# A change to a kernel

A Trainium2 kernel in raw Bass. Each change is traced through the code before it is run; then its result is given, and at the end why.

## The inputs

From the reference program:

~~~python
D_MODEL = 1024
BATCH = 1
SEQ = 256
DEPTH = 1
DEC_BATCH = 8
DEC_SEQ = 1
PAST_LEN = 2048
PAGE_SIZE = 128
D_CONV = D_MODEL
CONV_W = 3
D_SSM = D_MODEL
SSM_H = 16
SSM_GROUPS = D_SSM // SSM_H
STATE_N = 64
DT_MIN = 0.001
DT_MAX = 0.1
N_EXPERTS = 64
TOP_K = 8
N_ROUTE_GROUPS = 8
TOPK_GROUPS = 4
D_EXPERT = 256
D_SHARED = 256
ROUTED_SCALE = 2.5
LN_EPS = 1e-5
ALPHA = (2.0 * DEPTH) ** 0.25
BETA = (8.0 * DEPTH) ** -0.25
D_IN = 3 * D_CONV + D_SSM + 2 * D_MODEL
kernel_name = "hybrid_shortconv_s5_moe_decode_step"
F32 = jnp.float32
~~~

The reference program's inputs, by name, type and shape:

~~~text
x_prompt: float32 [1, 256, 1024]
x_sample: float32 [8, 1, 1024]
state_conv: float32 [1, 8, 2, 1024]
state_ssm_re: float32 [1, 8, 64, 64]
state_ssm_im: float32 [1, 8, 64, 64]
w_in: float32 [1, 1024, 6144]
b_in: float32 [1, 6144]
conv_w: float32 [1, 3, 1024]
w_conv_out: float32 [1, 1024, 1024]
a_re: float32 [1, 64, 64]
a_im: float32 [1, 64, 64]
log_dt: float32 [1, 64]
ssm_b_re: float32 [1, 64, 64, 16]
ssm_b_im: float32 [1, 64, 64, 16]
ssm_c_re: float32 [1, 64, 16, 64]
ssm_c_im: float32 [1, 64, 16, 64]
ssm_d: float32 [1, 1024]
w_glu: float32 [1, 1024, 1024]
b_glu: float32 [1, 1024]
w_ssm_out: float32 [1, 1024, 1024]
w_o: float32 [1, 1024, 1024]
ln1_g: float32 [1, 1024]
ln1_b: float32 [1, 1024]
w_router: float32 [1, 1024, 64]
router_bias: float32 [1, 64]
w_gate: float32 [1, 64, 1024, 256]
w_up: float32 [1, 64, 1024, 256]
w_down: float32 [1, 64, 256, 1024]
ws_gate: float32 [1, 1024, 256]
ws_up: float32 [1, 1024, 256]
ws_down: float32 [1, 256, 1024]
ln2_g: float32 [1, 1024]
ln2_b: float32 [1, 1024]
~~~

## The kernel

This version passes the check below. Parts that the changes do not touch are left out, as marked.

~~~python
from contextlib import ExitStack
import numpy as np
import concourse.bass as bass
from concourse import mybir
ALU = mybir.AluOpType
ACT = mybir.ActivationFunctionType
AX = mybir.AxisListType
F32 = mybir.dt.float32
I32 = mybir.dt.int32
BF16 = mybir.dt.bfloat16
P = 128
D = 1024
KC = D // P
LP = 256
NS = 8
T = LP + NS
G, H, N = 64, 16, 64
NT = G * N // P
# ... lines 19 to 23 left out
HC = KC // 2
E = 64
F = 256
FC = F // P
TOPK, RG, TOPG = 8, 8, 4
# ... lines 29 to 32 left out
TC = 3
# ... lines 34 to 43 left out
V_BIN = 0
# ... lines 45 to 60 left out
        self.eng, self.sem, self.n = eng, sem, 0
# ... lines 62 to 67 left out
def build(nc, x_t, w_front, vecs, b_sm, c_sm, h0, conv_state, w_router, w_gu, w_dn,
          o_y, o_conv_p, o_conv_s, o_ssm_p, o_ssm_s):
    with ExitStack() as ctx:
        def sb(name, shape, dt=F32):
            return ctx.enter_context(nc.sbuf_tensor(name, shape, dt))
        def sem(name):
            return ctx.enter_context(nc.semaphore(name))
        def carve(flat, *shapes):
            at, out = 0, []
            for shape in shapes:
                n = int(np.prod(shape))
                names = "abcd"[:len(shape)]
                v = flat[:, at:at + n].rearrange(f"p ({' '.join(names)}) -> p {' '.join(names)}", **{m: k for m, k in zip(names, shape)})
                out.append(v)
                at += n
            assert at <= flat.shape[1], (at, flat.shape)
            return out
        SL = 64
        SLOTS = 4
# ... lines 87 to 89 left out
        SUM_BANKS = (1, 7, 4, 5)
        SUMS = len(SUM_BANKS)
        MEAN_BANK, SQUARE_BANK = (4, 2), (7, 6)
        SHARED_BANKS = (7, 4, 5, 1)
        LAST_BANKS = (3, 6, 1, 7, 0, 5, 4, 3)
        vec = sb("vec", [P, NV])
        ident = sb("ident", [P, P])
        ones = sb("ones", [P, P])
# ... lines 98 to 101 left out
        sml = sb("sml", [P, 24, NT])
# ... lines 103 to 105 left out
        xT = sb("xT", [P, KC, T])
# ... lines 107 to 111 left out
        low = sb("low", [P, 6 * D])
        high = sb("high", [P, 2 * NT * T + 4096 + 2 * NT * SEG + NT * ROW + 2 * NT * 32 + 2 * NT * NS])
        b_in_sm, bb, bT = carve(low[:], (2, NT, 32), (2, NT, 32), (2, KC, P))
        prod_odd, = carve(low[:], (2, 4, UNIT * LP))
        gab, gbb = carve(low[:], (KC, T), (KC, T))
        xt, prod, cosT, sinT, decay, cS, h0s = carve(
            high[:], (2, NSEG, NT, ROW), (2, 4, UNIT * LP), (NT, SEG), (NT, SEG), (NT, ROW), (2, NT, 32), (2, NT, NS))
        x_rows, xg, dn_6, y_flat = carve(low[:], (D,), (KC, P), (FC, D), (2 * D,))
        y_terms, = carve(y_flat.bitcast(BF16)[:, 0:3 * D], (3, D))
        _, hT = carve(sml[:].rearrange("p a t -> p (a t)"), (64,), (FC, T))
        sil, wts = carve(mu[:].rearrange("p a t -> p (a t)"), (FC, T), (TC, E))
        hT_sl, h_sl, sil_sl = carve(mu[:].rearrange("p a t -> p (a t)"), (FC, 2 * SL), (F,), (F,))
        gu_ring, dn_ring, y_rest, _, gu_4 = carve(high[:], (SLOTS, KC, 2 * F), (SLOTS, FC, D), (D,), (64,), (KC, 2 * F))
        wr = y_rest[:, 0:KC * E].rearrange("p (k e) -> p k e", k=KC)
        xrow = [y_flat[:, 0:D], y_flat[:, D:2 * D], y_rest]
        scores, rt = carve(xg.rearrange("p k s -> p (k s)"), (TC, E), (4, TC, E))
        top8, cmp, before, scores_t = carve(x_rows, (TC, RG, 8), (TC, RG, RG), (RG, RG), (2 * P,))
        gu_5, = carve(ring[:].rearrange("p s k m -> p (s k m)"), (KC, 2 * F))
        dn_4, = carve(bgb[:].rearrange("p k t -> p (k t)"), (FC, D))
        dn_5, = carve(us[:].rearrange("p k t -> p (k t)"), (FC, D))
        dn_7, = carve(xcb[:].rearrange("p k t -> p (k t)"), (FC, D))
        SLOT_PAIRS = ((4, 5), (0, 1), (2, 3))
        DOWN_PAIRS = ((4, 5), (0, 1), (2, 3), (7, 5), (0, 1), (2, 3))
        gu = [gu_ring[:, i] for i in range(SLOTS)] + [gu_4, gu_5]
        dn = [dn_ring[:, i] for i in range(SLOTS)] + [dn_4, dn_5, dn_6, dn_7]
        val_flat, pos, s_flat, iota, pk_flat, small, group, token_no, sw_flat = carve(
            xT[:].rearrange("p k t -> p (k t)"), (TC * E * 3,), (TC, E), (2 * TC * SL,), (2, SL), (TC * E // 2,), (64,), (3, TC, RG), (T,), (T,))
        val, = carve(val_flat.bitcast(BF16), (TC, E, 2, 3))
        S, = carve(s_flat.bitcast(BF16), (2, TC, 2 * SL))
        sw, = carve(sw_flat.bitcast(BF16), (2, T))
        pk, = carve(pk_flat.bitcast(BF16), (TC, E))
# ... lines 143 to 152 stand in the diff
        router_bias = sml[:, 23, 0:1]
        psum = ctx.enter_context(nc.psum_tensor("banks", [P, 8, 512], F32))
        Y_BANK = (4, 5)
        X_BANKS = (psum[:, 0:2], psum[:, 2:4], psum[:, 4:6])
        scores_in = psum[:].rearrange("p b f -> p (b f)")[:, 6 * 512 - E:6 * 512 - E + TC * E].rearrange("p (c e) -> p c e", c=TC)
        s_vec, s_b, s_c, s_h0, s_cst = (sem(n) for n in ("vec_loaded", "b_loaded", "c_loaded", "h0_loaded", "cst_loaded"))
# ... lines 159 to 162 left out
        bank_free = [sem(f"bank{i}_free") for i in range(2)]
# ... lines 164 to 172 left out
        dve_own = sem("dve_own")
# ... lines 174 to 195 left out
        centered = sem("centered")
        squared = sem("squared")
        stat_out = sem("stat_out")
# ... lines 199 to 230 left out
        selected = sem("selected")
# ... lines 232 to 238 left out
        hx_ready = sem("hx_ready")
        dn_done = sem("dn_done")
        gain_ready = sem("gain_ready")
        first_term = sem("first_term_ready")
        rest_ready = sem("rest_ready")
        second_term = sem("second_term_ready")
# ... lines 245 to 254 stand in the diff
        numbers_ready = sem("token_numbers_ready")
        sw_ready = sem("sw_ready")
        combined = sem("combined")
        added = sem("added")
        y_ready = sem("y_ready")
        stored = sem("stored")
# ... lines 261 to 272 left out
        with nc.Block() as block:
            PER_TURN = 6
            TURNS = (PAIRS - 2) // PER_TURN
            MORE = (6, 5, 5, 6)
            MOST = TURNS + sum(MORE)
            assert 2 + PER_TURN * TURNS == PAIRS and len(MORE) == T // SL
# ... lines 279 to 285 stand in the diff
                    part = slice(KC // X_PARTS * i, KC // X_PARTS * (i + 1))
                    sp.dma_start(xT[:, part], x_t[:, part]).then_inc(x_in[i], 16)
                    sp.dma_start(ring[:, 0, part], w_front[0, :, P * part.start:P * part.stop]).then_inc(x_in[i], 16)
                    if i == 0:
                        sp.dma_start(vec[:], vecs).then_inc(s_vec, 16)
                for h in range(2):
                    sp.dma_start(ring[:, 1, HC * h:HC * h + HC], w_front[1, :, P * HC * h:P * HC * (h + 1)]).then_inc(second_strip[h], 16)
# ... lines 293 to 298 left out
                def load_gu(s, w, halves=range(2)):
                    for h in halves:
                        sp.dma_start(gu[s][:, HC * h:HC * h + HC], w[:, HC * 2 * F * h:HC * 2 * F * (h + 1)]).then_inc(gu_in[s][h], 16)
                parts = [("gu", 2, 0), ("dn", 2, 0), ("gu", 3, 1), ("dn", 3, 1), ("gu", 0, 4), ("dn", 4, 2), ("gu", 4, 2), ("dn", 5, 3), ("gu", E, 3), ("dn", E, 6)]
                for n in range(RING, STRIPS):
# ... lines 304 to 310 left out
                    if n == GLU + 2:
                        sp.wait_ge(fin_ready, 4)
                        sp.dma_start(o_ssm_p, sml[:, 18:20]).then_inc(ssm_stored, 16)
# ... lines 314 to 316 left out
                    if n > GLU + 2 and n % 2 == 0 and parts:
# ... lines 318 to 322 left out
                        else:
                            sp.dma_start(dn[s], w_dn[e]).then_inc(dn_in[s], 16)
                sp.wait_ge(strips_done, STRIPS)
                load_gu(5, w_gu[1])
                sp.dma_start(dn[4], w_dn[0]).then_inc(dn_in[4], 16)
                sp.wait_ge(stat_out, 2)
                sp.dma_start(dn[5], w_dn[1]).then_inc(dn_in[5], 16)
                sp.wait_ge(x1_scaled, KC)
                sp.dma_start(dn[7], w_dn[6]).then_inc(dn_in[7], 16)
# ... lines 332 to 337 left out
                sp.wait_ge(shared_gu, 2 * FC)
                load_gu(3, w_gu[5], [1])
                def refill(it, slots, downs, experts):
                    for h, through in enumerate((gu_mid, gu_done)):
                        sp.wait_ge(through, it + 1)
                        for s, e in zip(slots, experts):
                            sp.dma_start(gu[s][:, HC * h:HC * h + HC], w_gu[bass.ds(e, 1), :, HC * 2 * F * h:HC * 2 * F * (h + 1)].rearrange("o p f -> (o p) f")).then_inc(gu_in[s][h], 16)
                    sp.wait_ge(dn_done, it + 1)
                    for s, e in zip(downs, experts):
                        if s is not None:
                            sp.dma_start(dn[s], w_dn[bass.ds(e, 1)].rearrange("o p f -> (o p) f")).then_inc(dn_in[s], 16)
                sp.wait_ge(lists_ready, 1)
                refills = sp.value_load(rounds[0:1, 1:2], min_val=TURNS - 1, max_val=MOST - 1)
                for it in range(5):
                    refill(it, SLOT_PAIRS[it % 3], DOWN_PAIRS[(it + 3) % 6] if it else (None, 5), [2 * it + 6, 2 * it + 7])
                with sp.Fori(0, refills) as q:
                    for k in range(5, 5 + PER_TURN):
                        refill(q * PER_TURN + k, SLOT_PAIRS[k % 3], DOWN_PAIRS[(k + 3) % 6], [(q * (2 * PER_TURN) + (2 * k + 6 + j)) % E for j in range(2)])
# ... lines 356 to 362 left out
            def _(pool):
                st = Steps(pool, pool_own)
                st.did(pool.memset(ones[:], 1.0))
                st.did(pool.memset(ones16[:], 1.0))
                st.settle()
                pool.affine_select(out=ident[:], in_=ones[:], pattern=[[-1, P]], compare_op=ALU.is_equal,
                                   fill=0.0, base=0, channel_multiplier=1).then_inc(ident_ready, 1)
                pool.affine_select(out=tri[:], in_=ones[:], pattern=[[1, P]], compare_op=ALU.is_gt,
# ... lines 371 to 385 left out
                pool.affine_select(out=before, in_=ones[:, 0:RG * RG].rearrange("p (g h) -> p g h", g=RG), pattern=[[1, RG], [-1, RG]],
# ... lines 387 to 405 left out
                    gather(u)
                turns = n_turns(pool)
                def gather_next(it, u):
                    pool.wait_ge(idx_ready, it + 3)
                    pool.wait_ge(turned, it + 2)
                    gather(u)
# ... lines 412 to 417 stand in the diff
                act.activation(tri16[:], tri[:], ACT.Copy).then_inc(tri_ready, 1)
                act.wait_ge(angles_ready, 1)
                act.activation(sml[:, 8:10], sml[:, 8:10], ACT.Sin).then_inc(sines_ready, 1)
                act.wait_ge(s_vec, 16)
                def projected(n, out, func):
                    act.wait_ge(strips_done, n + 1)
                    act.activation(out[:, n % KC], psum[:, 6 + n % 2, 0:T], func,
                                   bias=vec[:, V_BIN + n:V_BIN + n + 1]).then_inc(bank_free[n % 2], 1)
                for n in range(US, TURN_AT):
                    projected(n, us, ACT.Identity)
                act.wait_ge(bt_turned, 1)
                for r in range(2):
                    act.activation(bT[:, r].rearrange("p (a c) s -> p a (c s)", a=2), psum[:, 2 * r:2 * r + 2, :], ACT.Copy).then_inc(bt_ready, 1)
                for n in range(TURN_AT, CG):
                    projected(n, us, ACT.Identity)
                for n in range(CG, XC):
                    projected(n, cgb, ACT.Identity)
                for n in range(XC, BG):
                    projected(n, xcb, ACT.Identity)
                for n in range(BG, GA):
                    projected(n, bgb, ACT.Identity)
# ... lines 439 to 446 left out
                for n in range(CONV - 1, GLU):
                    if n >= CONV:
                        act.wait_ge(strips_done, n + 1)
                        act.activation(bgb[:, n % KC], psum[:, 6 + n % 2, 0:T], ACT.Copy).then_inc(bank_free[n % 2], 1)
                    for c in range(KC):
                        if GELU_AFTER[c] == n:
                            gelu(c)
                for n in range(GLU, SSM):
                    act.wait_ge(strips_done, n + 1)
# ... lines 456 to 461 stand in the diff
                    act.wait_ge(var_ready, nth + 1)
                    act.activation(mu[:, 1], mu[:, 0], ACT.Abs_reciprocal_sqrt).then_inc(std_ready, 1)
                squares(0, r_)
                act.activation(sml[0:1, 22, 0:1], ones[0:1, 0:1], ACT.Sigmoid)
                act.wait_ge(bias_out, 1)
                act.activation(router_bias, psum[:, 1, 0:1], ACT.Copy).then_inc(bias_ready, 1)
# ... lines 468 to 470 left out
                act.activation(scores_t[:, 0:HT], logits_t, ACT.Sigmoid, bias=router_bias).then_inc(scores_ready, 1)
                for n in range(KC):
                    act.wait_ge(x1_scaled, n + 1)
                    act.activation(x1[:, n], x1[:, n], ACT.Identity, bias=vec[:, V_LN + KC + n:V_LN + KC + n + 1]).then_inc(x1_ready, 1)
                for c in range(TC):
                    act.wait_ge(xrow_turned, c + 1)
                    act.activation(xrow[c][0:tok[c]], psum[0:tok[c], 2 * (c % 2):2 * (c % 2) + 2].rearrange("p b f -> p (b f)"), ACT.Copy).then_inc(xrow_ready, 1)
                act.wait_ge(picks_ready, 1)
                act.activation(x_rows.rearrange("p (k m) -> p k m", m=P), ones[:].rearrange("p (o m) -> p o m", o=1).broadcast_to([P, KC, P]),
                               ACT.Copy, scale=0.0).then_inc(gathers_cleared, 1)
                turns = n_turns(act)
                def rows_in(it):
                    act.wait_ge(turned, it)
                    act.activation(xg.rearrange("p (b k) s -> p b (k s)", b=2), psum[:, 2:4], ACT.Copy).then_inc(xg_ready, 1)
                rows_in(1)
                for f in range(FC):
                    act.wait_ge(shared_gu, f + 1)
                    act.activation(sil[:, f], psum[:, SHARED_BANKS[f], 0:T], ACT.Silu).then_inc(shared_silu, 1)
                act.wait_ge(shared_gu, 2 * FC)
                act.wait_ge(x1_ready, KC)
                for n in range(KC):
                    act.activation(acc[:, n], x1[:, n], ACT.Copy, scale=ALPHA).then_inc(acc_ready, 1)
                def visit(it, u, first=False, last=False):
                    act.wait_ge(gu_done, it + 1)
                    if first:
                        act.wait_ge(shared_h, FC)
                    else:
                        act.wait_ge(hx_ready, it)
                    act.activation(sil_sl, psum[:, GU_BANK, 0:F], ACT.Silu).then_inc(silu_done, 1)
                    act.wait_ge(h_turned, it + 1)
                    act.activation(hT_sl.rearrange("p f s -> p (f s)"), psum[:, GU_BANK, 0:FC * 2 * SL], ACT.Copy).then_inc(hT_ready, 1)
                    if not last:
# ... lines 503 to 511 stand in the diff
                    act.activation(y_terms[:, 0], psum[:, 4:6].rearrange("p b f -> p (b f)"), ACT.Copy, scale=gain[:, u]).then_inc(first_term, 1)
                    act.wait_ge(rest_ready, it + 1)
                    act.activation(y_terms[:, 1], y_rest, ACT.Copy).then_inc(second_term, 1)
                visit(0, 0, first=True)
                with act.Fori(0, turns) as q:
                    for k in range(1, 1 + PER_TURN):
                        visit(q * PER_TURN + k, k % 2)
                visit(turns * PER_TURN + 1, 1, last=True)
                squares(1, acc)
                for n in range(KC):
                    act.wait_ge(y_scaled, n + 1)
                    act.activation(x1[:, n], x1[:, n], ACT.Identity, bias=vec[:, V_LN + 3 * KC + n:V_LN + 3 * KC + n + 1]).then_inc(y_ready, 1)
            @block.vector
            def _(dve):
                st = Steps(dve, dve_own)
                def do(ins):
                    st.did(ins)
                    st.settle()
                V = vec
                a_re, a_im, ldt = (V[:, c:c + NT] for c in (V_ARE, V_AIM, V_LDT))
                S_ = [sml[:, i] for i in range(24)]
# ... lines 533 to 592 left out
                while m < SEG:
# ... lines 594 to 608 left out
                    vc, vs, wc, ws = wc, ws, (S_[16] if wc is S_[14] else S_[14]), (S_[17] if ws is S_[15] else S_[15])
# ... lines 610 to 624 left out
                def turned_back(c, r):
                    for j in range(2):
                        k = 2 * c + j
                        at = slice(UNIT * k, UNIT * k + UNIT)
                        ct, sn = over_segments(cosT, k), over_segments(sinT, k)
                        nth = 4 * c + 2 * r + j
                        banks = X_BANKS[nth % 3]
# ... lines 632 to 634 left out
                        dve.wait_ge(bx_ready, nth + 1)
                        dve.tensor_tensor(half_prod(k, with_cos), by_segments(banks[:, :, 0:LP]), ct, ALU.mult)
                        last = dve.tensor_tensor(half_prod(k, with_sin), by_segments(banks[:, :, 0:LP]), sn, ALU.mult)
                        if r == 1:
                            last.then_inc(demod_done, 1)
# ... lines 640 to 736 left out
                for n in range(OUT, STRIPS):
                    dve.wait_ge(strips_done, n + 1)
                    dve.scalar_tensor_tensor(xcb[:, n % KC], xT[:, n % KC], ALPHA, psum[:, 6 + n % 2, 0:T], ALU.mult, ALU.add).then_inc(bank_free[n % 2], 1)
                for b in range(2):
                    dve.wait_ge(bank_free[b], STRIPS // 2)
                def center(nth, src, n):
                    dve.wait_ge(stat_out, 2 * nth + 1)
                    dve.scalar_tensor_tensor(src[:, n], psum[:, MEAN_BANK[nth], 0:T], -1.0 / D, src[:, n], ALU.mult, ALU.add).then_inc(centered, 1)
                def deviation(nth):
                    dve.wait_ge(centered, KC * (nth + 1))
                    dve.wait_ge(stat_out, 2 * nth + 2)
                    do(dve.tensor_scalar(mu[:, 0], psum[:, SQUARE_BANK[nth], 0:T], 1.0 / D, EPS, ALU.mult, ALU.add))
                    dve.sem_inc(var_ready, 1)
                    dve.wait_ge(std_ready, nth + 1)
# ... lines 751 to 764 left out
                for n in range(KC):
                    center(0, r_, n)
# ... lines 767 to 769 left out
                for half, tokens in enumerate((slice(0, HT), slice(P, T))):
                    rows = slice(E * half, E * half + E)
# ... lines 772 to 786 left out
                earlier = before.rearrange("p (o g) h -> p o g h", o=1).broadcast_to([P, TC, RG, RG])
                do(dve.tensor_tensor(cmp, other, me, ALU.is_equal))
                do(dve.tensor_tensor(cmp, cmp, earlier, ALU.mult))
                do(dve.tensor_reduce(cnt, cmp, AX.X, ALU.add))
                do(dve.tensor_tensor(cmp, other, me, ALU.is_gt))
                do(dve.tensor_reduce(rank, cmp, AX.X, ALU.add))
# ... lines 793 to 811 left out
                do(dve.tensor_reduce(cm, psum[:, 6, TC * E:TC * E + E], AX.X, ALU.max))
                def select(u, pair, nth):
# ... lines 814 to 817 left out
                    dve.wait_ge(select_ready, nth)
                    dve.tensor_scalar(p2, p2, -float(SL), None, ALU.add).then_inc(shifted, 1)
                def number(u, base):
                    dve.wait_ge(dve_idx, base + 2)
                    dve.tensor_scalar(dest[:, u], meta[:, u, 1:2], 0.0, BIG, ALU.is_equal, ALU.mult).then_inc(dve_idx, 1)
                    dve.wait_ge(dve_idx, base + 3)
                    dve.scalar_tensor_tensor(idx[:, u:u + 1], meta[:, u, 1:2], -1.0, dest[:, u], ALU.add, ALU.add).then_inc(idx_ready, 1)
                def indices(u, base):
                    for j in range(2):
                        h = slice(SL * j, SL * j + SL)
                        dve.tensor_reduce(meta[h, u], psum[h, 6, 6 * j:6 * j + 6].rearrange("p (q v) -> p q v", q=2), AX.X, ALU.add).then_inc(dve_idx, 1)
# ... lines 829 to 831 left out
                for u in range(2):
                    dve.wait_ge(selected, u + 1)
                    for j in range(2):
                        h = slice(SL * j, SL * j + SL)
                        dve.tensor_reduce(meta[h, u, 1:2], psum[h, 6, 3 * j:3 * j + 3], AX.X, ALU.add).then_inc(dve_idx, 1)
                    number(u, 3 * u)
                for i, more in enumerate(MORE):
                    st.did(dve.tensor_scalar(over[:, i:i + 1], cm, float(SL * (i + 1)), float(more), ALU.is_gt, ALU.mult))
                st.settle()
                do(dve.tensor_reduce(cm, over, AX.X, ALU.add))
# ... lines 842 to 844 left out
                do(dve.tensor_reduce(total, wts, AX.X, ALU.add))
# ... lines 846 to 853 left out
                for u in range(2):
                    dve.wait_ge(weights_out, u + 1)
                    for j in range(2):
                        h = slice(SL * j, SL * j + SL)
                        dve.tensor_reduce(meta[h, u, 0:1], psum[h, 6, 3 * j:3 * j + 3], AX.X, ALU.add).then_inc(weights_read, 1)
                for f in range(FC):
                    dve.wait_ge(shared_silu, f + 1)
                    dve.wait_ge(shared_gu, FC + f + 1)
                    dve.tensor_tensor(hT[:, f], sil[:, f], psum[:, SHARED_BANKS[FC + f], 0:T], ALU.mult).then_inc(shared_h, 1)
                turns = n_turns(dve)
                dve.wait_ge(numbers_ready, 1)
                dve.wait_ge(weights_read, 4)
                def add(n, first, bank):
# ... lines 867 to 872 stand in the diff
                    if not last:
# ... lines 874 to 879 stand in the diff
                            add(n, before, SUM_BANKS[n % SUMS])
                    dve.wait_ge(silu_done, it + 1)
                    dve.tensor_tensor(h_sl, sil_sl, psum[:, GU_BANK, F:2 * F], ALU.mult).then_inc(hx_ready, 1)
                    if before is not None:
                        for n in range(2, KC):
                            add(n, before, SUM_BANKS[n % SUMS])
                    if not last:
                        dve.wait_ge(selected, it + 3)
                        dve.wait_ge(turned, it + 1)
                        dve.wait_ge(sw_ready, it + 1)
                        dve.wait_ge(gain_ready, it + 1)
                        indices(u, it * 3 + 6)
                    if last:
                        return
                    dve.wait_ge(first_term, it + 1)
                    dve.scalar_tensor_tensor(y_rest, psum[:, 4:6].rearrange("p b f -> p (b f)"), gain[:, u], y_terms[:, 0], ALU.mult, ALU.subtract).then_inc(rest_ready, 1)
                    dve.wait_ge(rest_ready, it + 1)
                    dve.wait_ge(second_term, it + 1)
                    dve.tensor_tensor(y_terms[:, 2], y_rest, y_terms[:, 1], ALU.subtract).then_inc(y_split, 1)
                visit(0, 0)
                dve.wait_ge(acc_ready, KC)
                dve.sem_inc(added, 1)
                with dve.Fori(0, turns) as q:
                    for k in range(1, 1 + PER_TURN):
                        visit(q * PER_TURN + k, k % 2, before=q * (PER_TURN * KC) + KC * (k - 1))
# ... lines 905 to 924 stand in the diff
            @block.tensor
            def _(pe):
                def strip(n, rhs, rhs_ready=None, between=None):
                    if n >= 2:
                        pe.wait_ge(slot_loaded[n % RING], 16 * (n // RING + (0 if n % RING < 2 else 1)))
                        pe.wait_ge(bank_free[n % 2], n // 2)
                    for k in range(KC):
                        if rhs_ready is not None:
# ... lines 933 to 935 left out
                        if n == 1 and k % HC == 0:
                            pe.wait_ge(second_strip[k // HC], 16)
# ... lines 938 to 940 left out
                        if between is not None:
                            between(k)
                def state_inputs(c, r):
                    nth = 4 * c + 2 * r
                    if r == 0:
                        pe.wait_ge(bank_free[c % 2], c // 2 + 1)
                    if nth > 1:
                        pe.wait_ge(bx_used, nth - 1)
                    for i in range(PB):
                        rows = slice(32 * i, 32 * i + 32)
                        ins = pe.matmul(X_BANKS[(nth + i // UNIT) % 3][:, i % UNIT, 0:T], bT[rows, r, c, :], us[rows, c, :], start=True, stop=True)
# ... lines 952 to 962 left out
                def keep_warm(n, bank):
                    for _ in range(n):
                        pe.matmul(psum[:, bank, 0:P], ident[:], ident[:], start=True, stop=True)
                pe.wait_ge(ident_ready, 1)
                keep_warm(9, 0)
                for n in range(US, CG):
# ... lines 969 to 975 left out
                    strip(n, xT)
                for n in range(CG, GLU):
                    def inputs_between(k, n=n):
                        if k % HC == HC - 1:
                            state_inputs(n - X_FROM, k // HC)
# ... lines 981 to 986 left out
                    strip(n, xT if n < CONV else xcb, between=inputs_between if X_FROM <= n < X_FROM + KC else None)
                    if n in Y_AFTER:
                        outputs(Y_AFTER.index(n))
# ... lines 990 to 993 left out
                def column_sum(k, src, bank):
                    return pe.matmul(psum[:, bank, 0:T], ones[:], src[:, k], start=(k == 0), stop=(k == KC - 1))
                def sum_residual(k):
                    pe.wait_ge(bank_free[(OUT + k) % 2], (OUT + k) // 2 + 1)
                    return column_sum(k, r_, MEAN_BANK[0])
# ... lines 999 to 1002 left out
                sum_residual(KC - 1).then_inc(stat_out, 1)
                def sum_squares(nth):
                    for k in range(KC):
                        pe.wait_ge(squared, nth * KC + k + 1)
                        ins = column_sum(k, sq, SQUARE_BANK[nth])
                    ins.then_inc(stat_out, 1)
                pe.wait_ge(router_loaded, 16)
                for k in range(KC):
                    for half in range(2):
                        ins = pe.matmul(psum[E * half:E * half + E, 1, 0:1], wr[:, k], vec[:, V_LN + KC + k:V_LN + KC + k + 1], start=(k == 0), stop=(k == KC - 1))
                ins.then_inc(bias_out, 1)
                sum_squares(0)
                pe.wait_ge(gained, KC)
                for k in range(KC):
                    for half, tokens in enumerate((slice(0, HT), slice(P, T))):
                        ins = pe.matmul(psum[E * half:E * half + E, 0, 0:HT], wr_g[:, k], r_[:, k, tokens], start=(k == 0), stop=(k == KC - 1))
                ins.then_inc(logits_ready, 1)
                def turn_scores():
                    pe.wait_ge(scores_ready, 1)
                    for c, (half, at) in enumerate(((0, 0), (1, 0), (1, P))):
                        rows = slice(E * half, E * half + E)
# ... lines 1024 to 1044 left out
                shared_in(1, 0, HC)
# ... lines 1046 to 1059 left out
                def select(u, pair):
                    for c in range(TC):
                        ins = pe.matmul(psum[:, 6, 0:12], S[:, u, c], val[:, c, bass.ds(pair * 2, 2)].rearrange("p e q v -> p (e q v)"), start=(c == 0), stop=(c == TC - 1))
                    ins.then_inc(selected, 1)
# ... lines 1064 to 1067 left out
                shared_in(2, 0, HC)
                pe.wait_ge(select_ready, 1)
                select_part(0, 1, selected)
                pe.wait_ge(xrow_ready, TC)
                shared_in(3, 0, HC).then_inc(shared_mid, 1)
                pe.wait_ge(select_ready, 2)
                pe.wait_ge(idx_ready, 1)
                select_part(1, 1, selected)
                shared_in(1, HC, KC)
                shared_in(2, HC, KC)
# ... lines 1078 to 1081 left out
                select_part(0, 0, weights_out)
                shared_in(3, HC, KC)
                pe.wait_ge(weights_read, 2)
                select_part(1, 0, weights_out)
                turns = n_turns(pe)
                def combine_chunk(n, u, bank, shared=False):
# ... lines 1088 to 1106 stand in the diff
                            if k % HC == 0:
                                pe.wait_ge(gu_in[slots[j]][k // HC], loaded + (16 if slots[j] == 3 else 0))
                            ins = pe.matmul(psum[SL * j:SL * j + SL, GU_BANK, :], xg[:, k, SL * j:SL * j + SL], gu[slots[j]][:, k],
                                            start=(k == 0), stop=(k == KC - 1))
                        if k == HC - 1:
                            ins.then_inc(gu_mid, 1)
                    ins.then_inc(gu_done, 1)
# ... lines 1114 to 1119 stand in the diff
                        ins = pe.transpose(psum[:, GU_BANK, f * P:f * P + P], h_sl[:, f * P:f * P + P], ident[:])
                    ins.then_inc(h_turned, 1)
                    if gathers is not None:
                        pe.wait_ge(gathered[1 - u], gathers)
                        turn()
                        pe.wait_ge(select_ready, it + 3)
                        pe.wait_ge(idx_ready, it + 2)
                        pe.wait_ge(weights_read, 4)
                        select(u, (it + 2) % PAIRS)
# ... lines 1129 to 1135 stand in the diff
                    if before is not None:
                        pe.wait_ge(added, before + (KC + 1))
                    for h in range(2):
                        for f in range(FC):
                            for j in range(2):
                                ins = pe.matmul(psum[SL * j:SL * j + SL, 4 + h, :], hT_sl[:, f, SL * j:SL * j + SL],
                                                dn[downs[j]][:, f, h * 512:h * 512 + 512], start=(f == 0), stop=(f == FC - 1))
                        if gathers is None:
                            ins.then_inc(last_dn, 1)
                    if gathers is not None:
                        ins.then_inc(dn_done, 1)
# ... lines 1147 to 1181 stand in the diff
           ln1_g, ln1_b, w_router, router_bias, w_gate, w_up, w_down,
           ws_gate, ws_up, ws_down, ln2_g, ln2_b):
    import concourse.bacc as bacc
    from concourse.bass_utils import run_bass_kernel_spmd
    def a(x):
        return np.asarray(x)
# ... lines 1188 to 1199 left out
    bin_ = chunks(a(b_in)[0].reshape(6, D)[order])
# ... lines 1201 to 1207 left out
    for r, (b, c) in enumerate(((ssm_b_re, ssm_c_re), (ssm_b_im, ssm_c_im))):
# ... lines 1209 to 1218 left out
    def experts_out(w, n):
        return a(w).reshape(n, FC, P, D).transpose(0, 2, 1, 3).reshape(n, P, FC * D)
# ... lines 1221 to 1242 left out
    y = res["o_y"].transpose(2, 1, 0).reshape(T, D)
    conv_p = res["o_conv_p"].transpose(2, 1, 0).reshape(1, 1, 2, D)
    conv_s = res["o_conv_s"].transpose(3, 2, 1, 0).reshape(1, NS, 2, D)
# ... lines 1246 to 1248 left out
    return (c(y[:LP].reshape(1, LP, D)), c(y[LP:].reshape(NS, 1, D)), c(conv_p), c(ssm_p[0]), c(ssm_p[1]),
            c(conv_s), c(ssm_s[0]), c(ssm_s[1]))
~~~

## The check

Each version is built for the chip and then run in the instruction-level simulator with its race detector on. The run must end, and the outputs must be finite and agree with the reference within bounds. A version can fail by a data race, a semaphore race, a deadlock, NaN or inf, wrong values, a read of memory that it has not written, or a refusal by the build. The simulator fills memory that was never written with NaN and refuses most reads of bytes that still belong to an earlier tile. The race detector takes semaphore waits and drains, with what follows from them, as order. Queue order serves between TensorE's matmuls and transposes, except in the row-tile case below; on another engine it does not order a compute instruction's write after an earlier compute instruction's read, whatever the distance. It also counts as data races, when nothing orders them, two engines on one PSUM bank and 32-partition quadrant, reads included; two matmuls from different row tiles of one tiling mode into one bank and quadrant; and two Pool instructions in which different Q7 cores both read or both write the same 16 partitions, the cores being counted from each operand's start partition. A wait on an engine's compute instruction covers its earlier compute instructions. Most reads of SBUF or PSUM bytes last written under another tensor's name are refused, padding included.

## Change 1, to the kernel above

~~~diff
--- before.py
+++ after.py
@@ -143,10 +143,12 @@
         wr_g = y_flat[:, D:D + KC * E].rearrange("p (k e) -> p k e", k=KC)
         HT = T - P
         logits_t = y_flat[:, D + KC * E:D + KC * E + HT]
-        sw_last, channel_sum, sw_sums = carve(xT[:].rearrange("p k t -> p (k t)"), (T,), (T,), (2, T))
-        meta, dest, gain, row_sum = carve(sml[:].rearrange("p a t -> p (a t)"), (2, 2), (2, 1), (2, 1), (2, 1))
+        sw_last, channel_sum, both_sums = carve(xT[:].rearrange("p k t -> p (k t)"), (T,), (T,), (T,))
+        four_sums, two_sums = carve(gu_4.rearrange("p k f -> p (k f)"), (HC, T), (2, T))
+        meta, dest, gain, row_sum, gain_sum, mean_gain, row_bias = carve(sml[:].rearrange("p a t -> p (a t)"), (2, 2), (2, 1), (2, 1), (2, 1), (1,), (1,), (1,))
         r_, x1, sq = xcb[:], cgb[:], us[:]
         acc = x1
+        POOL_SQUARES = 6
         tok = [P, P, NS]
         x_dram = nc.dram_tensor("x_rows_dram", [T, D], F32, kind="Internal").ap()
         tokid = small[:, 0:TC]
@@ -245,10 +247,12 @@
         y_split = sem("y_split")
         last_dn = sem("last_dn_half_done")
         last_rows = sem("last_rows_ready")
-        shared_first = sem("shared_first_chunk_done")
-        shared_added = sem("shared_first_chunk_added")
         channels_summed = sem("channels_summed")
-        rows_summed = sem("rows_summed")
+        rows_summed = sem("last_but_one_rows_summed")
+        rows_read = sem("last_but_one_rows_read")
+        sum_centered = sem("sum_centered")
+        row_means = sem("last_row_means_ready")
+        last_squares_summed = sem("last_squares_summed")
         rows_moved = sem("rows_moved")
         h_turned = sem("h_turned")
         hT_ready = sem("hT_ready")
@@ -279,7 +283,8 @@
             def n_turns(eng):
                 eng.wait_ge(lists_ready, 1)
                 return eng.value_load(rounds[0:1, 0:1], min_val=TURNS, max_val=MOST)
-            HALVES = [slice(D // 2 * h, D // 2 * (h + 1)) for h in range(2)]
+            QUARTERS = 4
+            SHARED_AT = (None, (0, 1), (2,), (3,), (4,), (5,), (6, 7))
             @block.sync
             def _(sp):
                 for i in range(X_PARTS):
@@ -412,6 +417,20 @@
                 with pool.Fori(0, turns) as q:
                     for k in range(PER_TURN):
                         gather_next(q * PER_TURN + k, k % 2)
+                last = pool.snap(turns * (PER_TURN * KC) + 1)
+                pool.wait_ge(added, last)
+                chosen = pool.snap(turns * PER_TURN + 3)
+                pool.wait_ge(selected, chosen)
+                pool.tensor_tensor(four_sums, acc[:, 0:HC], acc[:, HC:KC], ALU.add).then_inc(channels_summed, 1)
+                pool.wait_ge(channels_summed, 1)
+                pool.tensor_tensor(two_sums, four_sums[:, 0:2], four_sums[:, 2:4], ALU.add).then_inc(channels_summed, 1)
+                pool.wait_ge(channels_summed, 2)
+                pool.tensor_tensor(channel_sum, two_sums[:, 0], two_sums[:, 1], ALU.add).then_inc(channels_summed, 1)
+                for k in range(1, POOL_SQUARES):
+                    pool.wait_ge(squared, KC + k + 1)
+                    if k > 1:
+                        pool.wait_ge(last_squares_summed, k - 1)
+                    pool.tensor_tensor(sq[:, 0], sq[:, 0], sq[:, k], ALU.add).then_inc(last_squares_summed, 1)
             @block.scalar
             def _(act):
                 act.wait_ge(before_ready, 1)
@@ -456,6 +475,8 @@
                     act.activation(xcb[:, n % KC], psum[:, 6 + n % 2, 0:T], ACT.Sigmoid,
                                    bias=vec[:, V_BGLU + n % KC:V_BGLU + n % KC + 1]).then_inc(bank_free[n % 2], 1)
                 def squares(nth, src):
+                    if nth:
+                        act.activation(sml[0:1, 22, 0:1], ones[0:1, 0:1], ACT.Abs_reciprocal_sqrt)
                     for n in range(KC):
                         act.wait_ge(centered, nth * KC + n + 1)
                         act.activation(sq[:, n], src[:, n], ACT.Square).then_inc(squared, 1)
@@ -503,9 +524,12 @@
                         rows_in(it + 2)
                     if last:
                         act.wait_ge(gain_ready, it + 1)
-                        for h, half in enumerate(HALVES):
-                            act.wait_ge(last_dn, h + 1)
-                            act.activation(y_rest[:, half], psum[:, 4 + h, :], ACT.Copy, scale=gain[:, u]).then_inc(last_rows, 1)
+                        act.wait_ge(last_dn, 2)
+                        act.wait_ge(row_means, 1)
+                        for q in range(QUARTERS):
+                            cols = slice(D // QUARTERS * q, D // QUARTERS * (q + 1))
+                            act.activation(y_rest[:, cols], psum[:, 4 + q // 2, D // QUARTERS * (q % 2):D // QUARTERS * (q % 2 + 1)], ACT.Identity,
+                                           bias=row_bias, scale=gain[:, u]).then_inc(last_rows, 1)
                         return
                     act.wait_ge(dn_done, it + 1)
                     act.wait_ge(gain_ready, it + 1)
@@ -867,6 +891,9 @@
                     dve.wait_ge(combined, first + (n + 1))
                     dve.tensor_tensor(acc[:, n], acc[:, n], psum[:, bank, 0:T], ALU.add).then_inc(added, 1)
                 def visit(it, u, before=None, last=False):
+                    if last:
+                        dve.wait_ge(dn_done, it)
+                        dve.tensor_reduce(row_sum[:, 0], psum[:, 4:6].rearrange("p b f -> p (b f)"), AX.X, ALU.add).then_inc(rows_read, 1)
                     dve.wait_ge(idx_ready, it + 1)
                     dve.tensor_scalar(sw_last if last else sw[:, u], token_no, meta[:, u, 1:2], None, ALU.is_equal).then_inc(sw_ready, 1)
                     dve.tensor_copy(gain[:, u], meta[:, u, 0:1]).then_inc(gain_ready, 1)
@@ -874,6 +901,13 @@
                         dve.wait_ge(selected, it + 1)
                         dve.wait_ge(shifted, it + 2)
                         select(u, (it + 2) % PAIRS, it + 3)
+                    if last:
+                        dve.wait_ge(channels_summed, 3)
+                        dve.wait_ge(rows_read, 1)
+                        do(dve.tensor_tensor(gain_sum, row_sum[:, 0], gain[:, 1 - u], ALU.mult))
+                        dve.scalar_tensor_tensor(both_sums, sw[:, 1 - u], gain_sum, channel_sum, ALU.mult, ALU.add).then_inc(rows_summed, 1)
+                        dve.wait_ge(gain_ready, it + 1)
+                        do(dve.tensor_scalar(mean_gain, gain[:, u], -1.0 / D, None, ALU.mult))
                     if before is not None:
                         dve.wait_ge(added, before + 1)
                         for n in range(2):
@@ -905,20 +939,17 @@
                 visit(turns * PER_TURN + 1, 1, before=turns * (PER_TURN * KC), last=True)
                 last = dve.snap(turns * (PER_TURN * KC) + KC)
                 dve.wait_ge(added, last + 1)
-                dve.wait_ge(shared_first, 1)
-                dve.tensor_tensor(acc[:, 0], acc[:, 0], psum[:, LAST_BANKS[0], 0:T], ALU.add).then_inc(shared_added, 1)
-                dve.wait_ge(shared_added, 1)
-                dve.tensor_reduce(channel_sum, acc.rearrange("p k t -> p t k"), AX.X, ALU.add).then_inc(channels_summed, 1)
-                for h, half in enumerate(HALVES):
-                    dve.wait_ge(last_rows, h + 1)
-                    do(dve.tensor_reduce(row_sum[:, h], y_rest[:, half], AX.X, ALU.add))
-                    dve.tensor_scalar(sw_sums[:, h], sw_last, row_sum[:, h], None, ALU.mult).then_inc(rows_summed, 1)
-                for n in range(KC + 2):
-                    if n < KC:
-                        add(n, last, LAST_BANKS[n])
-                    if n > 1:
-                        dve.wait_ge(added, last + n)
-                        center(1, acc, n - 2)
+                dve.wait_ge(stat_out, 3)
+                for n in range(KC):
+                    dve.scalar_tensor_tensor(acc[:, n], psum[:, MEAN_BANK[1], 0:T], -1.0 / D, acc[:, n], ALU.mult, ALU.add).then_inc(sum_centered, 1)
+                for h in range(2):
+                    dve.wait_ge(last_dn, h + 1)
+                    do(dve.tensor_reduce(row_sum[:, h], psum[:, 4 + h, :], AX.X, ALU.add))
+                dve.scalar_tensor_tensor(row_bias, row_sum[:, 0], row_sum[:, 1], mean_gain, ALU.add, ALU.mult).then_inc(row_means, 1)
+                for n in range(KC):
+                    dve.wait_ge(sum_centered, n + 1)
+                    dve.wait_ge(combined, last + (n + 1))
+                    dve.tensor_tensor(acc[:, n], acc[:, n], psum[:, LAST_BANKS[n], 0:T], ALU.add).then_inc(centered, 1)
                 deviation(1)
                 for n in range(KC):
                     dve.scalar_tensor_tensor(x1[:, n], acc[:, n], vec[:, V_LN + 2 * KC + n:V_LN + 2 * KC + n + 1], mu[:, 0], ALU.mult, ALU.mult).then_inc(y_scaled, 1)
@@ -1088,19 +1119,19 @@
                     for term in range(3):
                         ins = pe.matmul(psum[:, bank, 0:T], y_terms[:, term, n * P:n * P + P], sw[:, u], start=(term == 0 and not shared), stop=(term == 2))
                     ins.then_inc(combined, 1)
-                def shared_down(n, bank, alone=False):
+                def shared_down(n, bank):
                     for f in range(FC):
-                        ins = pe.matmul(psum[:, bank, 0:T], dn[6][:, f, n * P:n * P + P], hT[:, f], start=(f == 0), stop=(alone and f == FC - 1))
+                        ins = pe.matmul(psum[:, bank, 0:T], dn[6][:, f, n * P:n * P + P], hT[:, f], start=(f == 0), stop=False)
                     return ins
                 def combine(u, first, shared):
                     for n in range(KC):
                         if n >= SUMS:
                             pe.wait_ge(added, first + (n - SUMS + 2))
-                        if n == shared:
+                        if n in shared:
                             pe.wait_ge(dn_in[6], 16)
                             shared_down(n, SUM_BANKS[n % SUMS])
-                        combine_chunk(n, u, SUM_BANKS[n % SUMS], shared=(n == shared))
-                def visit(it, u, slots, downs, loaded, first_down=None, before=None, gathers=None, shared=None):
+                        combine_chunk(n, u, SUM_BANKS[n % SUMS], shared=(n in shared))
+                def visit(it, u, slots, downs, loaded, first_down=None, before=None, gathers=None, shared=()):
                     pe.wait_ge(xg_ready, it + 1)
                     for k in range(KC):
                         for j in range(2):
@@ -1114,6 +1145,8 @@
                     if before is not None:
                         pe.wait_ge(y_split, it)
                         pe.wait_ge(sw_ready, it)
+                        if gathers is None:
+                            pe.wait_ge(rows_read, 1)
                         combine(1 - u, before, shared)
                     pe.wait_ge(hx_ready, it + 1)
                     for f in range(FC):
@@ -1129,7 +1162,8 @@
                     if before is None:
                         pe.wait_ge(shared_h, FC)
                     if gathers is None:
-                        shared_down(0, LAST_BANKS[0], alone=True).then_inc(shared_first, 1)
+                        pe.wait_ge(rows_summed, 1)
+                        pe.matmul(psum[:, MEAN_BANK[1], 0:T], ones[:], both_sums, start=True, stop=True).then_inc(stat_out, 1)
                     for j in range(2):
                         pe.wait_ge(dn_in[downs[j]], loaded if downs[j] != 4 and downs[j] != 7 else first_down)
                     pe.wait_ge(hT_ready, it + 1)
@@ -1147,35 +1181,25 @@
                 def turn_of_pairs(q, shared):
                     for k in range(1, 1 + PER_TURN):
                         visit(q * PER_TURN + k, k % 2, SLOT_PAIRS[k % 3], DOWN_PAIRS[k % 6], q * 32 + (16 * (k // 3) + 16), q * 16 + (16 if k == 3 else 32),
-                              before=q * (PER_TURN * KC) + KC * (k - 1), gathers=q * 48 + 16 * ((k + 1) // 2 + 1), shared=k if shared else None)
+                              before=q * (PER_TURN * KC) + KC * (k - 1), gathers=q * 48 + 16 * ((k + 1) // 2 + 1), shared=SHARED_AT[k] if shared else ())
                 earlier = pe.value_load(rounds[0:1, 1:2], min_val=TURNS - 1, max_val=MOST - 1)
                 visit(0, 0, SLOT_PAIRS[0], DOWN_PAIRS[0], 16, 16, gathers=16)
                 with pe.Fori(0, earlier) as q:
                     turn_of_pairs(q, False)
                 turn_of_pairs(earlier, True)
-                visit(turns * PER_TURN + 1, 1, SLOT_PAIRS[1], DOWN_PAIRS[1], turns * 32 + 16, before=turns * (PER_TURN * KC), shared=PER_TURN + 1)
+                visit(turns * PER_TURN + 1, 1, SLOT_PAIRS[1], DOWN_PAIRS[1], turns * 32 + 16, before=turns * (PER_TURN * KC))
                 pairs = pe.snap(turns * PER_TURN + 2)
-                last = pe.snap(turns * (PER_TURN * KC) + KC)
-                def combine_last(n):
-                    pe.wait_ge(last_rows, 1 + n // HC)
+                pe.wait_ge(sw_ready, pairs)
+                for n in range(KC):
+                    pe.wait_ge(last_rows, QUARTERS if LAST_BANKS[n] in (4, 5) else 1 + n // 2)
+                    if LAST_BANKS[n] in LAST_BANKS[:n]:
+                        pe.wait_ge(centered, KC + LAST_BANKS.index(LAST_BANKS[n]) + 1)
                     pe.matmul(psum[:, LAST_BANKS[n], 0:T], y_rest[:, n * P:n * P + P], sw_last, start=True, stop=True).then_inc(combined, 1)
-                def mean_of(src, start=False, stop=False):
-                    return pe.matmul(psum[:, MEAN_BANK[1], 0:T], ones[:], src, start=start, stop=stop)
-                pe.wait_ge(sw_ready, pairs)
-                pe.wait_ge(channels_summed, 1)
-                mean_of(channel_sum, start=True)
-                pe.wait_ge(rows_summed, 1)
-                mean_of(sw_sums[:, 0])
-                pe.wait_ge(shared_added, 1)
-                for n in range(HC):
-                    combine_last(n)
-                pe.wait_ge(rows_summed, 2)
-                mean_of(sw_sums[:, 1], stop=True).then_inc(stat_out, 1)
-                for n in range(HC, KC):
-                    if n == KC - 1:
-                        pe.wait_ge(added, last + 2)
-                    combine_last(n)
-                sum_squares(1)
+                for k in range(POOL_SQUARES, KC):
+                    pe.wait_ge(squared, KC + k + 1)
+                    pe.matmul(psum[:, SQUARE_BANK[1], 0:T], ones[:], sq[:, k], start=(k == POOL_SQUARES), stop=False)
+                pe.wait_ge(last_squares_summed, POOL_SQUARES - 1)
+                pe.matmul(psum[:, SQUARE_BANK[1], 0:T], ones[:], sq[:, 0], start=False, stop=True).then_inc(stat_out, 1)
 def kernel(x_prompt, x_sample, state_conv, state_ssm_re, state_ssm_im,
            w_in, b_in, conv_w, w_conv_out, a_re, a_im, log_dt,
            ssm_b_re, ssm_b_im, ssm_c_re, ssm_c_im, ssm_d, w_glu, b_glu, w_ssm_out, w_o,
~~~

### Trace

1. Hunks in order.
- Carves: xT head becomes sw_last, channel_sum, both_sums; four_sums and two_sums lie in gu_4; gain_sum, mean_gain, row_bias join sml's head.
- Semaphores: shared_first and shared_added go; rows_read, sum_centered, row_means, last_squares_summed come; rows_summed is renamed.
- Constants: HALVES goes; QUARTERS and SHARED_AT come.
- Pool: a tail sums acc channels into channel_sum and adds sq chunks 1 to 5 into sq[:, 0].
- ACT: a dummy Abs_reciprocal_sqrt; the last visit writes y_rest in quarters with a bias.
- DVE: the last visit reads banks 4:6 and forms both_sums and mean_gain; the tail is rewritten.
- PE: shared chunks are spread by SHARED_AT; new waits, a one-matmul mean, a new last combine and a new square sum.

2. Carves. xT in floats: sw_last 0–264, channel_sum 264–528, both_sums 528–792. Underneath are val 0–576, pos 576–768, S from 768; iota starts at 1536. gu_4 holds 4096 floats and the new use is 1056 + 528 = 1584. The sml head grows to 4+2+2+2+1+1+1 = 13 floats, and hT occupies 64–592. Nothing overlaps hT.

3. May Pool write channel_sum over val while PE still selects? `selected` gets 2 from the start and one per visit 0..6T (T turns), 6T+3 in all. Pool waits `turns * PER_TURN + 3`, exactly the last. Closed. both_sums covers val's last 48 floats, pos and the first 24 floats of S. DVE reaches it after channels_summed 3, which carries `selected`, so PE's reads of S are done. DVE's own shift of p2 in visit 6T precedes the rows_read reduce, and `dve.wait_ge(rows_read, 1)` covers earlier DVE instructions.

4. Does Pool read acc between DVE adds? `added` gets one from the sem_inc and 8 per visit 1..6T: 48T+1. Pool waits that. The last visit's adds come after `dve.wait_ge(channels_summed, 3)` in DVE order, so no write of acc meets the Pool read, and the threshold cannot be met by a later add.

5. gu_4 as scratch. Slots (4, 5) serve visit 6T (k=6, SLOT_PAIRS[0]); the last visit uses (0, 1). Refills run it = 0..6T-2, the last one into slots (0, 1); slot 4 was last filled by it = 6T-3, for visit 6T. PE waited for that load, read it, then issued the combine that DVE's adds wait on. Pool's wait on added 48T+1 therefore follows both load and reads. The three Pool sums are chained by channels_summed 1 and 2, and all operands start at partition 0 in SBUF, so each Q7 core keeps its own partitions. The Trainium skill names such a wait across cores; the check, which takes no queue order on Pool, needs it here on the same cores too, and it is present.

6. Banks 4:6 in the last DVE visit. `dve.wait_ge(dn_done, it)` with it = 6T+1 is the full count from visits 0..6T. ACT's read of these banks in visit 6T ended before DVE passed first_term 6T+1. The next PE writer is combine at n=2 (bank 4), and PE waits rows_read 1 before combine. The Trainium skill counts bank × quadrant collisions even between reads; ACT's next read waits row_means, which follows DVE's. No pair is left open.

7. both_sums value. The last visit has u = 1, so gain[:, 0], sw[:, 0] and row_sum[:, 0] belong to visit 6T. ones.T @ both_sums gives the column sum of acc plus the pending rows. Are shared chunks all in acc by then? SHARED_AT[1..6] = (0,1),(2),(3),(4),(5),(6,7): each of 8 chunks once, all in the last turn, all added by 48T+1. shared_down uses start at f == 0 and combine_chunk then has start False; banks 1, 7, 4, 5 follow n % 4, with the added waits at n >= 4 unchanged. dn_in[6] is awaited each time, and shared_h in visit 0.

8. Deadlock around the last visit. DVE: dn_done, rows_read, sw_last, channels_summed, rows_summed, adds 0–1, h_sl, adds 2–7. PE: gu, rows_read, combine, hx_ready, transposes, rows_summed, mean matmul, down. Pool depends only on visit 6T. ACT's silu needs gu_done alone. PE's combine n=4 needs added 48T+2, which DVE gives after channels_summed. There is no cycle.

9. Mean. MEAN_BANK[1] = 2; ACT's last copy from banks 2:4 raised xg_ready 6T+2, which PE awaited at the visit's start. stat_out goes 2 to 3, and DVE waits 3. DVE then subtracts the mean from acc after `added, last + 1` = 48T+9, all adds.

10. Row bias. mean_gain = -gain/D, settled; row_sum[:, 0] is rewritten only after gain_sum's settle; each bank is read after its own last_dn. row_bias = (r0 + r1) · mean_gain, so each row in y_rest is gain·y minus its mean. Linear, matching the centered sum. row_means orders y_rest's overwrite after DVE's y_split read, and ACT awaits it before reading row_bias.

11. Last combine. Quarter q holds columns 256q onwards, chunk n needs quarter n//2, and PE waits 1 + n//2. Banks 5 and 4 (n = 5, 6) wait 4, after all ACT reads. Bank 3 recurs at n = 7: wait centered 8 + 0 + 1 = 9, DVE's read of n = 0. Banks 6, 1, 7 were last read by DVE ahead of row_means, which last_rows carries. For bank 0, the printed lines do not give GU_BANK's value; its ACT readers precede last_rows in any case. combined reaches last + n + 1 as DVE expects.

12. Squares. ACT waits centered 8 + n + 1. Pool k = 1 waits squared 10, so chunks 0 and 1 exist; each later k waits its predecessor by last_squares_summed. PE starts bank 6 at k = 6 after squared 15, hence after centered 15, so DVE's read of bank 6 (n = 1) is past. It adds chunk 7, then sq[:, 0] after count 5. 0..5 + 6 + 7 covers eight chunks; stat_out becomes 4, which deviation(1) awaits. us also holds dn_5, last read in visit 6T. The dummy write at sml row 22 repeats an earlier ACT dummy, with later waits through other engines between them.

13. Operand checks. Pool touches only SBUF. ACT Identity takes [P, 1] scale and bias. The bf16 sw with fp32 in1 is legal, and each DVE instruction has at most one PSUM tensor. `do` is used only outside loops, so the Steps count holds. Uses of removed names in left-out lines cannot be checked.

14. Forecast: no fault emerges. The riskiest new access is DVE's reduce of banks 4:6 against PE's combine, closed by `pe.wait_ge(rows_read, 1)`; next is Pool's write over val, closed by `pool.wait_ge(selected, chosen)`. A pass is expected.

Verdict before the run: it passes the check (chance of passing: 87 in 100).

### Result

The version passed the check. It also gave the right result on a Trainium2 chip.

## Why change 1 passed

A near version failed with a data race:

~~~text
PsumBankConflict: PSUM bank conflict (core 0): PE WRITE(banks) and the earlier DVE READ(banks) both use PSUM bank 4, partitions 0-31, and nothing orders them: the earlier instruction is DVE instruction #1154 and engine PE is only synchronized with DVE instructions through #1151.
Prior Instruction I-2568 : DVE TensorReduce wait:S[dn_done]>=R[DVE_tmp_2565] out=[dt.float32@sml_set+8:[[768, 128], [1, 1]]] in=[dt.float32@banks_set+2048:[[4096, 128], [1, 1024]]] op=AluOpType.add axis=AxisListType.X  update:S[dve_own]++1
[cut]
~~~

From that version to this one:

~~~diff
--- before.py
+++ after.py
@@ -250,4 +250,5 @@
         channels_summed = sem("channels_summed")
         rows_summed = sem("last_but_one_rows_summed")
+        rows_read = sem("last_but_one_rows_read")
         sum_centered = sem("sum_centered")
         row_means = sem("last_row_means_ready")
@@ -891,4 +892,7 @@
                     dve.tensor_tensor(acc[:, n], acc[:, n], psum[:, bank, 0:T], ALU.add).then_inc(added, 1)
                 def visit(it, u, before=None, last=False):
+                    if last:
+                        dve.wait_ge(dn_done, it)
+                        dve.tensor_reduce(row_sum[:, 0], psum[:, 4:6].rearrange("p b f -> p (b f)"), AX.X, ALU.add).then_inc(rows_read, 1)
                     dve.wait_ge(idx_ready, it + 1)
                     dve.tensor_scalar(sw_last if last else sw[:, u], token_no, meta[:, u, 1:2], None, ALU.is_equal).then_inc(sw_ready, 1)
@@ -900,6 +904,5 @@
                     if last:
                         dve.wait_ge(channels_summed, 3)
-                        dve.wait_ge(dn_done, it)
-                        do(dve.tensor_reduce(row_sum[:, 0], psum[:, 4:6].rearrange("p b f -> p (b f)"), AX.X, ALU.add))
+                        dve.wait_ge(rows_read, 1)
                         do(dve.tensor_tensor(gain_sum, row_sum[:, 0], gain[:, 1 - u], ALU.mult))
                         dve.scalar_tensor_tensor(both_sums, sw[:, 1 - u], gain_sum, channel_sum, ALU.mult, ALU.add).then_inc(rows_summed, 1)
@@ -1143,4 +1146,6 @@
                         pe.wait_ge(y_split, it)
                         pe.wait_ge(sw_ready, it)
+                        if gathers is None:
+                            pe.wait_ge(rows_read, 1)
                         combine(1 - u, before, shared)
                     pe.wait_ge(hx_ready, it + 1)
~~~

The change could most easily have broken at banks 4 and 5 in the last visit. DVE now reduces `psum[:, 4:6]` there, while PE's `combine` reuses those banks: `SUM_BANKS = (1, 7, 4, 5)` puts chunk 2 in bank 4. For chunks below 4, `combine` waits on no `added`. Without `rows_read`, the only waits on DVE before it in that visit are `y_split` and `sw_ready` at `it`, both met by the previous visit's DVE work.

`pe.wait_ge(rows_read, 1)`, under `if gathers is None`, holds PE until the reduce has completed.

The near version placed the reduce after `dve.wait_ge(channels_summed, 3)`, had it update only `dve_own`, and gave PE no such wait. Its message names that DVE TensorReduce, #1154, waiting on `dn_done`, against a PE write of bank 4, partitions 0-31, with PE synchronized only through #1151. The cut message does not name the PE write, but only chunk 2's combine fits: chunk 6, the next write to bank 4, waits on an `added` count that DVE reaches after the reduce.

The deciding rule, that two engines may not use one bank and quadrant unordered, comes from the stated check, the message and the Trainium skill's PSUM page. The move before the `sw_last` write also lets PE start without waiting for Pool's sums.

The trace in hindsight. The forecast was right. Step 6 decided it: it found chunk 2's write to bank 4 and closed it with `rows_read`, the pair that the near version's message reports.

Step 2 is false in "iota starts at 1536": 576 + 192 + 384 gives 1152. The new carves end at 792, so nothing changes.

Step 8 is false in "ACT's silu needs gu_done alone": the visit also runs `act.wait_ge(hx_ready, it)`. Visit 6T meets it, so no cycle follows.

Step 11 left the unprinted value of `GU_BANK` open, though its argument does not depend on it, and step 13 left removed names in omitted lines open; the run shows that neither hid a fault in this build. The chip run gave the right result.

To carry over. When a change gives an engine a new read of a PSUM bank that TensorE reuses, find TensorE's next write to that bank and check that a wait before it covers the new read itself, and not only earlier work of that engine.
